# Hybrid transformer layer with forgetting and sparse attention plus SwiGLU feed-forward

A Trainium2 kernel in Tile, and a series of changes to it. Each change is traced through the code, then its result is given.

The kernel keeps tokens on the free axis and splits fp32 matmul operands into a high part (ScalarE copy) and a remainder (VectorE subtract), so that `mm3` sums three matmuls into one PSUM tile. Attention runs as generators that `weave` interleaves: projections of the next head run while `nsa` or `fox` works on the current one. The output projection then writes the residual to DRAM, accumulates its squares in `acc`, and stores seven-product operand forms in `formm` and two parts of `bigm`. The gate/up loop runs 22 times over two sets of four PSUM tiles; `gate_out` and `up_out` drain one set while the next accumulates, and the down projection makes two passes over 44 weight blocks into eight PSUM tiles. The scheduler orders accesses by tracked overlaps, gives each tile a slot of its tag at its first write, and releases it after all of its accessors.

## The inputs

The reference program's inputs, by name, type and shape:

~~~text
x: float32 [1, 512, 2048]
attn_norm: float32 [1, 2048]
w_in: float32 [1, 2048, 5664]
fox_forget_bias: float32 [1, 8]
fox_q_norm: float32 [1, 128]
fox_k_norm: float32 [1, 128]
nsa_q_norm: float32 [1, 128]
cmp_k_norm: float32 [1, 128]
slc_k_norm: float32 [1, 128]
win_k_norm: float32 [1, 128]
cmp_pos_k: float32 [1, 32, 128]
cmp_pos_v: float32 [1, 32, 128]
cmp_w_k: float32 [1, 32, 128, 128]
cmp_w_v: float32 [1, 32, 128, 128]
w_out: float32 [1, 2048, 2048]
ffn_norm: float32 [1, 2048]
w_gate: float32 [1, 2048, 5632]
w_up: float32 [1, 2048, 5632]
w_down: float32 [1, 5632, 2048]
~~~

## The kernel

This version passes the check below.

~~~python
from contextlib import ExitStack
import concourse.bass as bass
import concourse.tile as tile
from concourse import mybir
from concourse._compat import with_exitstack
from concourse.masks import make_identity
F32 = mybir.dt.float32
FR = mybir.dt.float32r
AF = mybir.ActivationFunctionType
OP = mybir.AluOpType
AX = mybir.AxisListType
PSUM = bass.MemoryType.PSUM
P = 128
D = 2048
T = 512
NK = D // P
HD = 128
NH = 8
NB = T // P
DFF = 5632
NF = DFF // P
NJ = NF // 2
NG = 4
HALF = 8
SCALE = HD ** -0.5
EPS = 1e-6
BIG = 1e30
FAR = 1e33
V_FQ, V_FK, V_NQ, V_CK, V_SK, V_WK = range(6)
V_AN = 6
V_FN = V_AN + NK
V_PK = V_FN + NK
V_PV = V_PK + 32
V_N = V_PV + 32
POFF = (0, 128, 384, 768)
TOFF = (0, 512, 1024, 896)
PROD = ((1, 2, 0, 0), (6, 1, 1, 0), (0, 0, 2, 0), (5, 5, 0, 1), (3, 4, 1, 1), (4, 3, 2, 1), (2, 6, 3, 0))
FORM = 2 * 7 * 256
@with_exitstack
def hybrid_layer(ctx: ExitStack, tc: tile.TileContext, xT, vec, ffb, wfg, wfirst, win, cmpw, wout, wgu, wdn, out):
    nc = tc.nc
    pers = ctx.enter_context(tc.tile_pool(name="pers", bufs=1))
    att = ctx.enter_context(ExitStack())
    ctx.enter_context(tc.tile_pool(name="pad", bufs=1, side="right")).tile([P, 16], F32, name="pad")
    wst_ = ctx.enter_context(ExitStack())
    wpl = wst_.enter_context(tc.tile_pool(name="wpl", bufs=1, side="right"))
    oxp = att.enter_context(tc.tile_pool(name="oxp", bufs=1))
    ap_ = att.enter_context(tc.tile_pool(name="att", bufs=1))
    ps = ctx.enter_context(tc.tile_pool(name="ps", bufs=1, space=PSUM))
    nc.scalar.preload_act_table_set("natural_log_exp_and_others")
    vt = pers.tile([P, V_N], F32, name="vt")
    bigm = pers.tile([P, 16 * 2 * T], FR, name="bigm")
    def big(i):
        return bigm[:, i * 2 * T:(i + 1) * 2 * T].rearrange("p (s t) -> p s t", s=2)
    def ftile(name):
        return pers.tile([P, T], F32, tag="f", name=name, bufs=4)
    def split(dst, src, scale=None, neg=None):
        if scale is None:
            nc.scalar.activation(dst[:, 0], src, AF.Copy)
            nc.vector.tensor_tensor(dst[:, 1], src, dst[:, 0].bitcast(F32), op=OP.subtract)
        else:
            nc.scalar.activation(dst[:, 0], src, AF.Copy, scale=scale)
            nc.vector.scalar_tensor_tensor(dst[:, 1], src, scale, dst[:, 0].bitcast(F32),
                                           op0=OP.mult, op1=OP.subtract)
    def load_w(src, name):
        n = src.shape[-1]
        st = wpl.tile([P, HALF * P], F32, tag="ws", name=f"ws_{name}", bufs=3)
        nc.sync.dma_start(st[:, :n], src)
        wp = wpl.tile([P, 2, HALF * P], FR, tag="wp", name=f"wp_{name}", bufs=2)
        split(wp[:, :, :n], st[:, :n])
        return wp
    def mm3(o, lh, ll, rh, rl, start, stop):
        nc.tensor.matmul(o, lh, rh, start=start, stop=False)
        nc.tensor.matmul(o, lh, rl, start=False, stop=False)
        nc.tensor.matmul(o, ll, rh, start=False, stop=stop)
    def run(steps):
        for _ in steps:
            pass
    def weave(main, side, n, m, d=0, r=0):
        done = 0
        for i, _ in enumerate(main):
            while done * (n - d) < (i + 1 - d) * (m - r) and next(side, side) is not side:
                done += 1
        run(side)
    def gemm_steps(o, srcs, mov, name):
        k = 0
        for j, src in enumerate(srcs):
            wp = load_w(src, f"{name}_{j}")
            for kk in range(src.shape[-1] // P):
                s = slice(kk * P, (kk + 1) * P)
                mm3(o, wp[:, 0, s], wp[:, 1, s], mov[k][:, 0, :], mov[k][:, 1, :],
                    k == 0, k == len(mov) - 1)
                k += 1
                yield
        assert k == len(mov)
    def gemm(*args):
        run(gemm_steps(*args))
    nc.scalar.dma_start(vt, vec)
    def v1(i):
        return vt[:, i:i + 1]
    ident = pers.tile([P, P], F32, name="ident")
    make_identity(nc, ident)
    onesf = ftile("onesf")[:, :P]
    nc.vector.memset(onesf, 1.0)
    ones = pers.tile([P, P], FR, name="ones")
    nc.vector.tensor_copy(ones, onesf)
    identr = ap_.tile([P, NH], FR, name="identr")
    nc.vector.tensor_copy(identr, ident[:, :NH])
    def rsqrt(dst, src, n, tmp):
        nc.scalar.activation(dst, src, AF.Ln, scale=1.0 / n, bias=EPS)
        nc.scalar.activation(dst, dst, AF.Exp, scale=-0.5)
        nc.scalar.activation(tmp, dst, AF.Square)
        nc.vector.scalar_tensor_tensor(tmp, src, n * EPS, tmp, op0=OP.add, op1=OP.mult)
        nc.vector.tensor_scalar(tmp, tmp, -0.5 / n, 1.5, op0=OP.mult, op1=OP.add)
        nc.vector.tensor_tensor(dst, dst, tmp, op=OP.mult)
    def colsum(o, src, fr):
        split(fr, src)
        nc.tensor.matmul(o, ones, fr[:, 0], start=True, stop=False)
        nc.tensor.matmul(o, ones, fr[:, 1], start=False, stop=True)
    xg = []
    acc = pers.tile([P, T], F32, name="acc")
    rstd = pers.tile([P, T], F32, name="rstd")
    def row_rstd(name):
        fr = ap_.tile([P, 2, T], FR, tag="fr", name=f"fr_{name}")
        o = ps.tile([P, T], F32, tag="m", name=f"ps_{name}")
        colsum(o, acc, fr)
        rsqrt(rstd, o, float(D), ftile(f"tmp_{name}"))
    E = ap_.tile([P, T], F32, tag="ck", name="E")
    nc.gpsimd.iota(E, pattern=[[-1, T]], base=384, channel_multiplier=1, allow_small_or_imprecise_dtypes=True)
    nc.gpsimd.affine_select(E, E, pattern=[[-1, T]], compare_op=OP.is_ge, fill=FAR, base=384, channel_multiplier=1)
    dc = ap_.tile([P, NB, 32], F32, name="dc")
    nc.gpsimd.iota(dc, pattern=[[P, NB], [-16, 32]], base=-31, channel_multiplier=1, allow_small_or_imprecise_dtypes=True)
    mc = ap_.tile([P, NB, 32], F32, name="mc")
    nc.vector.tensor_scalar(mc, dc, 0.0, None, op0=OP.is_ge)
    nc.gpsimd.affine_select(dc, dc, pattern=[[P, NB], [-16, 32]], compare_op=OP.is_ge, fill=FAR, base=-31, channel_multiplier=1)
    pc = []
    for g in range(2):
        t = ap_.tile([P, NB, 64], F32, name=f"pc{g}")
        nc.vector.memset(t, 0.0)
        pc.append(t)
    gneg = ap_.tile([P, 2], F32, name="gneg")
    nc.vector.tensor_scalar_mul(gneg[:, 0:1], v1(V_FQ), -SCALE)
    nc.vector.tensor_scalar_mul(gneg[:, 1:2], v1(V_NQ), -SCALE)
    nproj = [0]
    def scaled(z, name, early=False):
        t = oxp.tile([P, T], F32, tag="ox", name=f"t_{name}", bufs=16) if early else ftile(f"t_{name}")
        nc.vector.tensor_tensor(t, z, rstd, op=OP.mult)
        return t
    def proj(name):
        z = ps.tile([P, T], F32, tag="g", name=f"ps_{name}", bufs=2)
        i = nproj[0]
        nproj[0] += 1
        yield from gemm_steps(z, [win[i, 0], win[i, 1]], xg, name)
        return scaled(z, name)
    live = {}
    def normed(name, gain, tag, bufs):
        t = yield from proj(name)
        sq = ftile(f"sq_{name}")
        nc.scalar.activation(sq, t, AF.Square)
        yield
        fr = ap_.tile([P, 2, T], FR, tag="fr", name=f"fr_{name}")
        o = ps.tile([P, T], F32, tag="m", name=f"ss_{name}")
        colsum(o, sq, fr)
        yield
        y = ftile(f"y_{name}")
        rsqrt(y, o, float(HD), ftile(f"tmp_{name}"))
        nc.vector.scalar_tensor_tensor(t, t, gain, y, op0=OP.mult, op1=OP.mult)
        r = ap_.tile([P, 2, T], FR, tag=tag, name=name, bufs=bufs)
        split(r, t)
        live[name] = r
    def value(name):
        t = yield from proj(name)
        yield
        o = ps.tile([P, T], F32, tag="t", name=f"vT_{name}", bufs=2)
        for i in range(NB):
            nc.tensor.transpose(o[:, i * P:(i + 1) * P], t[:, i * P:(i + 1) * P], ident)
        r = ap_.tile([P, 2, T], FR, tag="kv", name=name, bufs=5)
        split(r, o)
        live[name] = r
    class Branch:
        def __init__(self, name, q, k, v, nbs, gcol):
            self.name, self.q, self.k, self.v, self.nbs, self.gcol = name, q, k, v, nbs, gcol
        def scores(self):
            name, q, k = self.name, self.q, self.k
            self.p = p = ap_.tile([P, 1280], F32, tag="p", name=f"p_{name}", bufs=2)
            st = ap_.tile([P, 3, NB], F32, tag="st", name=f"st_{name}", bufs=4)
            for i in reversed(range(NB)):
                n = P * (i + 1)
                s = ps.tile([P, T], F32, tag="s", name=f"s_{name}{i}", bufs=2)
                qs = slice(i * P, n)
                mm3(s[:, :n], q[:, 0, qs], q[:, 1, qs], k[:, 0, :n], k[:, 1, :n], True, True)
                pi = p[:, POFF[i]:POFF[i] + n]
                nc.vector.tensor_tensor_reduce(pi, s[:, :n], self.nbs(i), 1.0, 3e38, OP.add, OP.min, st[:, 0, i:i + 1])
                nc.scalar.activation(pi, pi, AF.Exp, scale=-1.0, bias=st[:, 0, i:i + 1], accum_out=st[:, 1, i:i + 1])
                yield
            nc.vector.tensor_scalar_max(st[:, 2], st[:, 1], 1e-30)
            nc.vector.reciprocal(st[:, 2], st[:, 2])
            if self.gcol is not None:
                nc.vector.tensor_tensor(st[:, 2], st[:, 2], gate[:, :, self.gcol], op=OP.mult)
            for i in reversed(range(NB)):
                pi = p[:, POFF[i]:POFF[i] + P * (i + 1)]
                nc.vector.tensor_scalar_mul(pi, pi, st[:, 2, i:i + 1])
        def transposes(self):
            name, p = self.name, self.p
            self.pt = pt = ap_.tile([P, 2, 1280], FR, tag="pt", name=f"pt_{name}")
            for js in ((0,), (1, 3), (2,)):
                b = ps.tile([P, T], F32, tag="t", name=f"pT_{name}{js[0]}", bufs=2)
                o0 = TOFF[js[0]]
                w = 0
                for j in js:
                    for i in range(j, NB):
                        c = TOFF[j] - o0 + (i - j) * P
                        nc.tensor.transpose(b[:, c:c + P], p[:, POFF[i] + j * P:POFF[i] + (j + 1) * P], ident)
                        w += P
                split(pt[:, :, o0:o0 + w], b[:, :w])
                yield
        def pv(self, o, start, stop):
            v, pt = self.v, self.pt
            for n, j in enumerate((0, 1, 3, 2)):
                c = slice(TOFF[j], TOFF[j] + T - j * P)
                vs = slice(j * P, (j + 1) * P)
                mm3(o[:, j * P:], v[:, 0, vs], v[:, 1, vs], pt[:, 0, c], pt[:, 1, c],
                    start and n == 0, stop and n == NB - 1)
                yield
    oT = {}
    def keep(h, o):
        oT[h] = oxp.tile([P, T], F32, tag="ox", name=f"o{h}", bufs=16)
        nc.scalar.activation(oT[h], o, AF.Copy)
    def windows(which, pos):
        for half in range(2):
            if half == 0:
                xb = [ap_.tile([P, 2, T], FR, tag="q", name=f"xb_{which}{hl}", bufs=2) for hl in range(2)]
                xb = [b.rearrange("p g t -> p (g t)") for b in xb]
            else:
                xb = ap_.tile([P, 2, 1280], FR, tag="pt", name=f"xb_{which}")
                xb = [xb[:, hl, :2 * T] for hl in range(2)]
            for g in range(2):
                c = slice(g * T, (g + 1) * T)
                tmp = ftile(f"xt_{which}{half}{g}")
                pv = vt[:, None, pos + 16 * half:pos + 16 * half + 16].to_broadcast([P, 32, 16])
                nc.vector.tensor_tensor(tmp.rearrange("p (n l) -> p n l", l=16),
                                        tokens[which][g].rearrange("p (n l) -> p n l", l=16), pv, op=OP.add)
                nc.scalar.activation(xb[0][:, c], tmp, AF.Copy)
                nc.vector.tensor_tensor(xb[1][:, c], tmp, xb[0][:, c].bitcast(F32), op=OP.subtract)
                yield
            live[which, half] = xb
    def compress(which):
        z = ps.tile([P, 2, P], F32, tag="m", name=f"z_{which}")
        wi = 0 if which == "kc" else 4
        for b in range(8):
            st = oxp.tile([P, T], F32, tag="ox", name=f"ws_{which}{b}", bufs=16)
            nc.sync.dma_start(st, cmpw[wi + b // 2, :, b % 2 * T:(b % 2 + 1) * T])
            wp = ap_.tile([P, 2, T], FR, tag="kv", name=f"wp_{which}{b}", bufs=5)
            split(wp, st)
            for jj in range(4):
                l = 4 * b + jj
                xh, xl = live[which, l // 16]
                m = 64 if l < 16 else 63
                ws = slice(jj * P, (jj + 1) * P)
                at = bass.ds(l, m, step=16)
                nc.tensor.matmul(z[:m], xh[:, at], wp[:, :, ws], start=(l == 0), stop=False)
                nc.tensor.matmul(z[:m, 0], xl[:, at], wp[:, 0, ws], start=False, stop=(l == 31))
                yield
        r = ftile(f"zs_{which}")[:64, :P]
        nc.scalar.activation(r, z[:64, 0], AF.Copy)
        nc.vector.tensor_tensor(r, r, z[:64, 1], op=OP.add)
        if which == "kc":
            zks = ftile("zks")[:64, :P]
            ss = ap_.tile([64, 4], F32, name="ss")
            nc.scalar.activation(zks, r, AF.Square, accum_out=ss[:, 0:1])
            rsqrt(ss[:, 1:2], ss[:, 0:1], float(HD), ss[:, 2:3])
            nc.vector.tensor_scalar_mul(zks, r, ss[:, 1:2])
            yield
            zkT = ps.tile([P, 64], F32, tag="t", name="zkT", bufs=2)
            nc.tensor.transpose(zkT, zks, ident[:64, :64])
            split(Kc, zkT, v1(V_CK))
        else:
            split(Vc, r)
    def compressed(h, q, o):
        g = h // 4
        slope = 2.0 ** -(h + 1)
        s = ps.tile([P, NB, 64], F32, tag="m", name=f"sc{h}")
        gs = slice(32 * g, 32 * g + 32)
        for i in range(NB):
            qs = slice(i * P, (i + 1) * P)
            nc.tensor.matmul(s[:, i, :], q[:, 0, qs], Kc[:, :, gs], start=True, stop=False)
            nc.tensor.matmul(s[:, i, 32:64], q[:, 1, qs], Kc[:, 0, gs], start=False, stop=True)
        t = ap_.tile([P, NB, 32], F32, tag="ct", name=f"ct{h}", bufs=2)
        st = ap_.tile([P, 3, NB], F32, tag="st", name=f"stc{h}", bufs=4)
        nc.vector.scalar_tensor_tensor(t, dc, slope, s[:, :, 0:32], op0=OP.mult, op1=OP.add)
        nc.vector.tensor_tensor(t, t, s[:, :, 32:64], op=OP.add)
        nc.vector.tensor_reduce(st[:, 0], t, axis=AX.X, op=OP.min)
        nc.vector.tensor_tensor(t, t, st[:, 0, :, None].to_broadcast([P, NB, 32]), op=OP.subtract)
        nc.scalar.activation(t, t, AF.Exp, scale=-1.0)
        nc.vector.tensor_tensor(t, t, mc, op=OP.mult)
        nc.vector.tensor_reduce(st[:, 1], t, axis=AX.X, op=OP.add)
        nc.vector.tensor_scalar_max(st[:, 2], st[:, 1], 1e-30)
        nc.vector.reciprocal(st[:, 2], st[:, 2])
        nc.vector.tensor_tensor(st[:, 2], st[:, 2], gate[:, :, 3 * h], op=OP.mult)
        nc.vector.tensor_tensor(pc[g][:, :, gs], t, st[:, 2, :, None].to_broadcast([P, NB, 32]), op=OP.mult)
        yield
        b = ps.tile([P, T], F32, tag="t", name=f"pcT{h}", bufs=2)
        for i in range(NB):
            nc.tensor.transpose(b[:64, i * P:(i + 1) * P], pc[g][:, i, :], ident)
        pt = ap_.tile([P, 2, T], FR, tag="fr", name=f"ptc{h}")
        split(pt[:64], b[:64])
        yield
        mm3(o, Vc[:, 0], Vc[:, 1], pt[:64, 0], pt[:64, 1], False, False)
        yield
    gate = ap_.tile([P, NB, 24], F32, name="gate")
    cumr = ap_.tile([P, 2, T], FR, name="cumr")
    ncq = ap_.tile([P, NB, NH], F32, name="ncq")
    Kc = ap_.tile([P, 2, 64], FR, name="Kc")
    Vc = ap_.tile([64, 2, P], FR, name="Vc")
    tokens = {}
    def gates():
        tp = ps.tile([P, NB, 64], F32, tag="t", name="ps_fgT", bufs=2)
        for i in range(NB):
            nc.tensor.transpose(tp[:, i, :], tokens["fg"][:64, i * P:(i + 1) * P], ident[:64, :64])
        yield
        tf = ftile("tf")[:, :NB * 32].rearrange("p (i c) -> p i c", c=32)
        nc.scalar.activation(tf, tp[:, :, :32], AF.Copy)
        nc.vector.tensor_tensor(tf, tf, tp[:, :, 32:], op=OP.add)
        bf = ap_.tile([P, NH], F32, name="bf")
        nc.sync.dma_start(bf, bass.AP(tensor=ffb.tensor, offset=ffb.offset, ap=[[0, P], [1, NH]]))
        nc.scalar.activation(gate, tf[:, :, 8:32], AF.Exp, scale=-1.0)
        nc.vector.tensor_scalar_add(gate, gate, 1.0)
        nc.vector.reciprocal(gate, gate)
        lf = ap_.tile([P, 3, NB, NH], F32, name="lf")
        nc.vector.tensor_tensor(lf[:, 0], tf[:, :, 0:8], bf[:, None, :].to_broadcast([P, NB, NH]), op=OP.add)
        nc.vector.scalar_tensor_tensor(lf[:, 1], lf[:, 0], -1.0, lf[:, 0], op0=OP.mult, op1=OP.min)
        nc.scalar.activation(lf[:, 1], lf[:, 1], AF.Exp)
        nc.scalar.activation(lf[:, 1], lf[:, 1], AF.Ln, bias=1.0)
        nc.vector.scalar_tensor_tensor(lf[:, 2], lf[:, 0], 0.0, lf[:, 1], op0=OP.min, op1=OP.subtract)
        lfr = ap_.tile([P, 2, NB, NH], FR, name="lfr")
        split(lfr, lf[:, 2])
        tri = ap_.tile([P, T], FR, tag="fr", name="tri")
        trif = ftile("trif")
        nc.vector.memset(trif, 1.0)
        nc.gpsimd.affine_select(trif, trif, pattern=[[1, T]], compare_op=OP.is_ge, fill=0.0, base=0, channel_multiplier=-1)
        nc.vector.tensor_copy(tri, trif)
        yield
        cu = ps.tile([P, T], F32, tag="m", name="ps_cum")
        for j in range(NB):
            for hl in range(2):
                nc.tensor.matmul(cu[:NH, j * P:], lfr[:, hl, j, :], tri[:, :T - j * P],
                                 start=(j == 0 and hl == 0), stop=(j == NB - 1 and hl == 1))
        yield
        cum = ftile("cum")
        nc.vector.tensor_copy(cum[:NH], cu[:NH])
        split(cumr[:NH], cum[:NH])
        yield
        tq = ps.tile([P, NB, NH], F32, tag="t", name="ps_cq", bufs=2)
        for i in range(NB):
            nc.tensor.transpose(tq[:, i, :], cum[:NH, i * P:(i + 1) * P], ident[:NH, :NH])
        nc.vector.tensor_scalar_mul(ncq, tq, -1.0)
    def nsa(h):
        g = h // 4
        q = live.pop(f"qn{h}")
        nb = ap_.tile([P, T], F32, tag="nb", name=f"nb{h}", bufs=2)
        nc.gpsimd.tensor_scalar(nb, E, 2.0 ** -(h + 1), 0.0, op0=OP.mult, op1=OP.add)
        o = ps.tile([P, T], F32, tag="o", name=f"on{h}")
        s, w = [Branch(f"{b}{h}", q, live[f"k{m}{g}"], live[f"v{m}{g}"],
                       lambda i: nb[:, T - P * (i + 1):], 3 * h + c)
                for b, m, c in (("s", "s", 1), ("w", "w", 2))]
        c = compressed(h, q, o)
        yield from s.scores()
        yield from w.scores()
        next(c)
        yield
        yield from s.transposes()
        next(c)
        yield
        yield from s.pv(o, True, False)
        yield from c
        yield from w.transposes()
        yield from w.pv(o, False, True)
        keep(NH + h, o)
    def fox(h):
        q, k, v = [live.pop(f"{m}f{h}") for m in "qkv"]
        b = ps.tile([P, T], F32, tag="m", name=f"ck{h}")
        for hl in range(2):
            nc.tensor.matmul(b, identr[:NH, h:h + 1].to_broadcast([NH, P]), cumr[:NH, hl],
                             start=(hl == 0), stop=(hl == 1))
        ck = ap_.tile([P, T], F32, tag="ck", name=f"ckb{h}")
        nc.scalar.activation(ck, b, AF.Copy)
        yield
        o = ps.tile([P, T], F32, tag="o", name=f"of{h}")
        def nbs(i):
            n = P * (i + 1)
            nb = ap_.tile([P, T], F32, tag="nb", name=f"nbf{h}{i}", bufs=2)
            nc.gpsimd.tensor_scalar(nb[:, :n], ck[:, :n], ncq[:, i, h:h + 1], 1.0, op0=OP.add, op1=OP.mult)
            nc.gpsimd.affine_select(nb[:, n - P:n], nb[:, n - P:n], pattern=[[-1, P]], compare_op=OP.is_ge,
                                    fill=BIG, base=0, channel_multiplier=1)
            return nb[:, :n]
        f = Branch(f"f{h}", q, k, v, nbs, None)
        yield from f.scores()
        yield from f.transposes()
        yield from f.pv(o, True, True)
        keep(h, o)
    def chain(*gens):
        for g in gens:
            yield from g
    def nsa_q(h):
        return normed(f"qn{h}", gneg[:, 1:2], "q", 2)
    def fox_qkv(h):
        yield from normed(f"qf{h}", gneg[:, 0:1], "q", 2)
        yield from normed(f"kf{h}", v1(V_FK), "kv", 5)
        yield from value(f"vf{h}")
    first = [ps.tile([P, T], F32, tag=tag, name=f"ps_first{i}", bufs=n)
             for i, (tag, n) in enumerate((("s", 2), ("s", 2), ("t", 2), ("t", 2), ("o", 1)))]
    for k in range(NK):
        xs = oxp.tile([P, T], F32, tag="ox", name=f"x_{k}", bufs=16)
        nc.sync.dma_start(xs, xT[k])
        ws = oxp.tile([P, T], F32, tag="ox", name=f"w0_{k}", bufs=16)
        nc.sync.dma_start(ws, wfirst[k])
        t = big(k)
        split(t, xs, v1(V_AN + k))
        wp = wpl.tile([P, 2, HALF * P], FR, tag="wp", name=f"w0p_{k}", bufs=2)
        split(wp[:, :, :T], ws)
        if k == 0:
            wst = wpl.tile([P, HALF * P], F32, tag="ws", name="ws_fg", bufs=3)[:, :NK * 32]
            nc.sync.dma_start(wst, wfg)
            wst = wst.rearrange("p (k c) -> p k c", c=32)
            wf = wpl.tile([P, NK, 2, 32], FR, tag="wp", name="wf", bufs=2)
            nc.scalar.activation(wf[:, :, 0], wst, AF.Copy)
            nc.vector.tensor_tensor(wf[:, :, 1], wst, wf[:, :, 0].bitcast(F32), op=OP.subtract)
        for j in range(4):
            c = slice(j * P, (j + 1) * P)
            mm3(first[j], wp[:, 0, c], wp[:, 1, c], t[:, 0], t[:, 1], k == 0, k == NK - 1)
        for hl in range(2):
            nc.tensor.matmul(first[4][:64], wf[:, k], t[:, hl], start=(k == 0 and hl == 0),
                             stop=(k == NK - 1 and hl == 1))
        if k == 0:
            nc.scalar.activation(acc, xs, AF.Square)
        else:
            sq = ftile(f"sq{k}")
            nc.scalar.activation(sq, xs, AF.Square)
            nc.vector.tensor_tensor(acc, acc, sq, op=OP.add)
        xg.append(t)
    ks0 = normed("ks0", v1(V_SK), "kv", 5)
    next(ks0)
    row_rstd("r1")
    def unload():
        for j, which in enumerate(("kc", "vc")):
            tokens[which] = []
            for g in range(2):
                tokens[which].append(scaled(first[2 * j + g], f"{which}{g}", True))
                yield
        fg = oxp.tile([P, T], F32, tag="ox", name="fg", bufs=16)
        nc.vector.tensor_tensor(fg[:64], first[4][:64], rstd[:64], op=OP.mult)
        tokens["fg"] = fg
        yield
    N, NS, F, FS = 18, 26, 53, 12
    weave(ks0, unload(), N, 5, 9)
    weave(value("vs0"), windows("kc", V_PK), N - 1, 4, 4)
    weave(normed("kw0", v1(V_WK), "kv", 5), chain(compress("kc"), windows("vc", V_PV)), N, 37)
    weave(value("vw0"), compress("vc"), N - 1, 32)
    weave(nsa_q(0), gates(), N, 4, 2)
    for h in range(3):
        weave(nsa_q(h + 1), nsa(h), N, NS, 7, 17)
    weave(normed("ks1", v1(V_SK), "kv", 5), nsa(3), N, NS, 7, 17)
    run(value("vs1"))
    run(normed("kw1", v1(V_WK), "kv", 5))
    run(value("vw1"))
    run(nsa_q(4))
    for h in range(4, 7):
        weave(nsa_q(h + 1), nsa(h), N, NS, 7, 17)
    weave(chain(normed("qf0", gneg[:, 0:1], "q", 2), normed("kf0", v1(V_FK), "kv", 5)), nsa(7), 2 * N, NS, 6)
    run(value("vf0"))
    for h in range(NH - 1):
        weave(fox_qkv(h + 1), fox(h), F, FS, 4, 0)
    last = fox(NH - 1)
    order = list(range(NH, 2 * NH)) + list(range(NH))
    om = []
    for i, h in enumerate(order[:-1]):
        t = big(i)
        split(t, oT[h])
        om.append(t)
    run(last)
    t = big(NK - 1)
    split(t, oT[NH - 1])
    om.append(t)
    att.close()
    ffp = ctx.enter_context(tc.tile_pool(name="ffp", bufs=1, reuse_waits="tile"))
    dr = ctx.enter_context(tc.tile_pool(name="dr", bufs=1, space=bass.MemoryType.DRAM))
    x1d = [dr.tile([P, T], F32, name=f"x1d{n}") for n in range(NK)]
    ad = [dr.tile([P, 2, T], F32, name=f"ad{j}") for j in range(NJ)]
    formm = ffp.tile([P, 6 * FORM], FR, name="formm")
    def cut(m, at, n):
        return m[:, at:at + n]
    where = [(formm, i * FORM) for i in range(6)] + [(bigm, 0), (bigm, 3 * FORM)]
    forms = [cut(m, at, FORM).rearrange("p (s f t) -> p s f t", s=2, f=7) for m, at in where]
    def make_forms(pair, raw):
        nc.vector.tensor_tensor(raw[:, 3:5], raw[:, 7:8].to_broadcast([P, 2, 256]), raw[:, 0:3:2], op=OP.subtract)
        nc.vector.tensor_tensor(raw[:, 5], raw[:, 4], raw[:, 0], op=OP.subtract)
        nc.vector.tensor_tensor(raw[:, 6], raw[:, 5], raw[:, 1], op=OP.add)
        split(forms[pair].rearrange("p s f t -> p s (f t)"), raw[:, 0:7].rearrange("p f t -> p (f t)"))
    for m in range(NK):
        pair, second = m // 2, m % 2
        n = pair + HALF * second
        z = ps.tile([P, T], F32, tag="g", name=f"po{n}", bufs=2)
        steps = gemm_steps(z, [wout[n, 0], wout[n, 1]], om, f"o{n}")
        if m == NK - 1:
            for _ in range(4):
                next(steps)
            make_forms(HALF - 2, late)
        run(steps)
        xr = ftile(f"xr{n}")
        nc.sync.dma_start(xr, xT[n])
        t = ftile(f"x1_{n}")
        nc.vector.tensor_tensor(t, z, xr, op=OP.add)
        nc.scalar.dma_start(x1d[n], t)
        if not second:
            raw = ffp.tile([P, 8, 256], F32, tag="r", name=f"raw{pair}", bufs=2)
        nc.scalar.activation(raw[:, 1:3] if second else raw[:, 0:8:7], t.rearrange("p (h t) -> p h t", h=2), AF.Copy,
                             scale=v1(V_FN + n))
        sq = xr
        nc.scalar.activation(sq, t, AF.Square)
        if m == 0:
            nc.vector.tensor_copy(acc, sq)
        else:
            nc.vector.tensor_tensor(acc, acc, sq, op=OP.add)
        if second:
            if pair == HALF - 2:
                late = raw
            else:
                make_forms(pair, raw)
    cnt = [0, 0]
    wst_.close()
    fpl = ctx.enter_context(tc.tile_pool(name="fpl", bufs=1, side="right", reuse_waits="tile"))
    def ctile(name):
        return fpl.tile([P, 2, T], F32, tag="c", name=name, bufs=4)
    spare = [ctile(f"c_{i}") for i in range(4)]
    def group(src):
        i = cnt[0]
        cnt[0] += 1
        pool, tag, bufs = (ffp, "r", 2) if i % 3 else (fpl, "r0", 1)
        r = pool.tile([P, 8, 256], F32, tag=tag, name=f"r{i}", bufs=bufs)
        w = cut(bigm, FORM * (1 + i % 2), FORM).rearrange("p (s f c) -> p s f c", s=2, f=7)
        nc.sync.dma_start(r[:, 0:4].rearrange("p f c -> p (f c)"), src)
        nc.vector.tensor_tensor(r[:, 4:6], r[:, 1:3], r[:, 0:1].to_broadcast([P, 2, 256]), op=OP.add)
        nc.vector.tensor_tensor(r[:, 6], r[:, 4], r[:, 2], op=OP.add)
        nc.vector.tensor_tensor(r[:, 7], r[:, 6], r[:, 3], op=OP.add)
        split(w.rearrange("p s f c -> p s (f c)"), r[:, 1:8].rearrange("p f c -> p (f c)"))
        return w
    def evict(q, name):
        c = spare.pop() if spare else ctile(f"c_{name}")
        live[name] = c
        e = ftile(f"e_{name}")
        s1, v = e[:, 0:256], e[:, 256:512]
        u = c[:, 0, 256:512]
        nc.scalar.activation(s1, q[2][:, 0:256], AF.Copy)
        nc.vector.tensor_tensor(c[:, 0].rearrange("p (h t) -> p h t", h=2), q[0].rearrange("p (h t) -> p h t", h=2),
                                s1[:, None, :].to_broadcast([P, 2, 256]), op=OP.add)
        yield
        nc.vector.tensor_tensor(v, q[2][:, 256:512], u, op=OP.subtract)
        nc.vector.tensor_tensor(c[:, 1].rearrange("p (h t) -> p h t", h=2), q[1].rearrange("p (h t) -> p h t", h=2),
                                v[:, None, :].to_broadcast([P, 2, 256]), op=OP.add)
        yield
        nc.vector.tensor_tensor(u, u, q[1][:, 256:512], op=OP.subtract)
        nc.vector.tensor_tensor(u, q[3][:, 0:256], u, op=OP.add)
    def row_rstd2(os):
        fr = big(15)
        split(fr, acc)
        tmp = ftile("tmp_r2")
        for h, o in enumerate(os):
            c = slice(h * 256, (h + 1) * 256)
            for hl in range(2):
                nc.tensor.matmul(o, ones, fr[:, hl, c], start=False, stop=(hl == 1), skip_group_check=True)
            rsqrt(rstd[:, c], o, float(D), tmp[:, c])
    def gate_out(j, q):
        yield from evict(q, f"g{j}")
        g = live[f"g{j}"]
        nc.vector.tensor_tensor(g, g, rstd[:, None, :].to_broadcast([P, 2, T]), op=OP.mult)
        nc.scalar.activation(g, g, AF.Silu)
        yield
    def up_out(j, q):
        yield from evict(q, f"u{j}")
        g, u = live.pop(f"g{j}"), live.pop(f"u{j}")
        nc.vector.tensor_tensor(u, u, g, op=OP.mult)
        nc.scalar.dma_start(ad[j], u)
        yield
    SETS = (("s", "s", "t", "o"), ("g", "g", "m", "t"))
    BUFS = {"s": 2, "t": 2, "g": 2, "o": 1, "m": 1}
    pending = iter(())
    for j in range(NJ):
        for which in range(2):
            q = [ps.tile([P, T], F32, tag=tag, name=f"q{which}{j}_{i}", bufs=BUFS[tag])
                 for i, tag in enumerate(SETS[which])]
            for g in range(NG):
                w = group(wgu[which, j, g])
                for kk in range(2):
                    k = 2 * g + kk
                    a = forms[k]
                    cs = slice(kk * P, (kk + 1) * P)
                    for fa, fb, b, h in PROD:
                        o = q[b][:, h * 256:(h + 1) * 256]
                        for n, (wp, xp) in enumerate(((0, 0), (0, 1), (1, 0))):
                            nc.tensor.matmul(o, w[:, wp, fb, cs], a[:, xp, fa], start=(k == 0 and h == 0 and n == 0),
                                             stop=(k == HALF - 1 and n == 2), skip_group_check=True)
                if j == 0 and which == 1 and g == 1:
                    row_rstd2([sets[0][3][:, 256:512], q[3][:, 256:512]])
                next(pending, None)
            run(pending)
            sets = [q]
            pending = (up_out if which else gate_out)(j, q)
    def wdown(p, k):
        st = fpl.tile([P, HALF * P], F32, tag="c", name=f"wd{p}_{k}", bufs=4)
        wp = cut(formm, (p * NF + k) % 6 * 4 * T, 4 * T).rearrange("p (s c) -> p s c", s=2)
        nc.sync.dma_start(st, wdn[p, k])
        split(wp, st)
        return wp
    def adown(p, k):
        if k % 2 == 0:
            live["a"] = ffp.tile([P, 2, T], F32, tag="r", name=f"a{p}_{k}", bufs=2)
            nc.sync.dma_start(live["a"], ad[k // 2])
        t = cut(formm, 24 * T + (p * NF + k) % 9 * 2 * T, 2 * T).rearrange("p (s t) -> p s t", s=2)
        split(t, live["a"][:, k % 2])
        return t
    for p in range(2):
        z = [ps.tile([P, T], F32, tag=tag, name=f"pd{p}{i}", bufs=BUFS[tag])
             for i, tag in enumerate(SETS[0] + SETS[1])]
        def finish(n):
            m = p * HALF + n
            if n % 4 == 0:
                live["x"] = fpl.tile([P, 4, T], F32, tag="r0", name=f"x1r{m}", bufs=1)
                for i in range(4):
                    nc.sync.dma_start(live["x"][:, i], x1d[m + i])
            y = ftile(f"y{m}")
            nc.vector.tensor_tensor(y, z[n], rstd, op=OP.mult)
            nc.vector.tensor_tensor(y, y, live["x"][:, n % 4], op=OP.add)
            nc.sync.dma_start(out[m], y)
        def block(ks, parts, last=False):
            wa = []
            for k in ks:
                wp = wdown(p, k)
                wa.append((k, wp, adown(p, k)))
                if p == 0:
                    next(pending, None)
            for ns in parts:
                for k, wp, a in wa:
                    for n in ns:
                        c = slice(n * P, (n + 1) * P)
                        mm3(z[n], wp[:, 0, c], wp[:, 1, c], a[:, 0], a[:, 1], k == 0, k == NF - 1)
                if last:
                    for n in ns:
                        finish(n)
        halves = [range(4), range(4, HALF)]
        block((0, 1), halves)
        for k in range(2, NF - 4, 2):
            block((k, k + 1), [range(HALF)])
        run(pending)
        if p == 0:
            block(range(NF - 4, NF - 2), [range(HALF)])
            block(range(NF - 2, NF), halves, True)
        else:
            block(range(NF - 4, NF), [(n,) for n in range(HALF)], True)
def _tiles(w, np):
    k, n = w.shape
    w = w.reshape(2, k // (2 * P), P, n // P, P)
    return np.ascontiguousarray(w.transpose(3, 0, 2, 1, 4)).reshape(n // P, 2, P, -1)
def _blocks(w, np):
    w = w.reshape(2, NG, 2, P, -1, 2, P)
    w = np.stack([w[0, ..., 1, :], w[0, ..., 0, :], w[1, ..., 1, :], w[1, ..., 0, :]])
    return np.ascontiguousarray(w.transpose(4, 1, 3, 0, 2, 5)).reshape(-1, NG, P, 4 * 2 * P)
def kernel(x, attn_norm, w_in, fox_forget_bias, fox_q_norm, fox_k_norm, nsa_q_norm, cmp_k_norm, slc_k_norm,
           win_k_norm, cmp_pos_k, cmp_pos_v, cmp_w_k, cmp_w_v, w_out, ffn_norm, w_gate, w_up, w_down):
    import numpy as np
    import concourse.bacc as bacc
    from concourse.bass_utils import run_bass_kernel_spmd
    def f(a):
        return np.asarray(a)[0]
    wi = f(w_in)
    cut = {}
    at = 0
    for name, width in (("qf", 1024), ("kf", 1024), ("vf", 1024), ("ff", 8), ("qn", 1024), ("kc", 256), ("vc", 256),
                        ("ks", 256), ("vs", 256), ("kw", 256), ("vw", 256), ("gt", 24)):
        cut[name] = at
        at += width
    names = []
    for g in range(2):
        names += [(m, g) for m in ("ks", "vs", "kw", "vw")] + [("qn", 4 * g + r) for r in range(4)]
    for h in range(NH):
        names += [("qf", h), ("kf", h), ("vf", h)]
    cols = [wi[:, cut[m] + P * i:cut[m] + P * (i + 1)] for m, i in names]
    fg = np.concatenate([wi[:, cut["ff"]:cut["ff"] + 8], wi[:, cut["gt"]:cut["gt"] + 24]], axis=1)
    vec = np.concatenate(
        [np.stack([f(a) for a in (fox_q_norm, fox_k_norm, nsa_q_norm, cmp_k_norm, slc_k_norm, win_k_norm)], axis=1),
         f(attn_norm).reshape(NK, P).T, f(ffn_norm).reshape(NK, P).T, f(cmp_pos_k).T, f(cmp_pos_v).T], axis=1)
    wo = f(w_out).reshape(2, NH * P, D)[::-1].reshape(D, D)
    cw = [f(w).reshape(4, 8, P, P).transpose(0, 2, 1, 3).reshape(4, P, 8 * P) for w in (cmp_w_k, cmp_w_v)]
    wd = f(w_down).reshape(NF, P, 2, HALF * P).transpose(2, 0, 1, 3)
    arrays = {
        "xT": f(x).T.reshape(NK, P, T),
        "vec": vec,
        "ffb": f(fox_forget_bias),
        "wfg": fg.reshape(NK, P, 32).transpose(1, 0, 2).reshape(P, NK * 32),
        "wfirst": wi[:, cut["kc"]:cut["kc"] + 4 * P].reshape(NK, P, 4 * P),
        "win": _tiles(np.concatenate(cols, axis=1), np),
        "cmpw": np.concatenate(cw, axis=0),
        "wout": _tiles(wo, np),
        "wgu": np.stack([_blocks(f(w_gate), np), _blocks(f(w_up), np)]),
        "wdn": wd,
    }
    arrays = {n: np.ascontiguousarray(a) for n, a in arrays.items()}
    nc = bacc.Bacc("TRN2", target_bir_lowering=False, num_devices=1)
    args = [nc.dram_tensor(n, a.shape, mybir.dt.from_np(a.dtype), kind="ExternalInput").ap()
            for n, a in arrays.items()]
    args.append(nc.dram_tensor("out", (NK, P, T), F32, kind="ExternalOutput").ap())
    with tile.TileContext(nc) as tc:
        hybrid_layer(tc, *args)
    r = run_bass_kernel_spmd(nc, [arrays], core_ids=[0])
    y = r.results[0]["out"]
    return np.ascontiguousarray(y.reshape(D, T).T)[None]
~~~

## The check

Each version is built for the chip and then run in the instruction-level simulator with its race detector on. The run must end, and the outputs must be finite and agree with the reference within bounds. A version can fail by a data race (a PSUM bank conflict among them), a semaphore race, a deadlock, NaN or inf, wrong values, a read of memory that it has not written, or a refusal by the build. The simulator fills memory that was never written with NaN and refuses most reads of bytes that still belong to an earlier tile. Tile gives a tile its slot at its first write; tiles of one tag take their slots in the order in which the code first writes them, while other ready work may be reordered; a deadlock over slots is found when the kernel is built.

## Change 1, to the kernel above

~~~diff
--- before.py
+++ after.py
@@ -41,7 +41,6 @@
     nc = tc.nc
     pers = ctx.enter_context(tc.tile_pool(name="pers", bufs=1))
     att = ctx.enter_context(ExitStack())
-    ctx.enter_context(tc.tile_pool(name="pad", bufs=1, side="right")).tile([P, 16], F32, name="pad")
     wst_ = ctx.enter_context(ExitStack())
     wpl = wst_.enter_context(tc.tile_pool(name="wpl", bufs=1, side="right"))
     oxp = att.enter_context(tc.tile_pool(name="oxp", bufs=1))
~~~

The change deletes the right-side pool `pad` and its one 64-byte-per-partition tile, so `wpl` and later `fpl` are placed without it. Two things are to be checked: whether no instruction reads or writes the `pad` tile, and whether `fpl` tiles at their new addresses wait for the last accesses to the `wpl` tiles they overlie.

The deleted line calls `.tile([P, 16], F32, name="pad")` and binds the result to no variable, so the tile has no name that an instruction could take as an operand. `wst_`, `wpl` and `fpl` are defined without reference to it. Every instruction keeps its operands, and the right-side base moves to the edge of the memory.

`wpl` has three `"ws"` slots of 4096 bytes and two `"wp"` slots of 8192 bytes, 28672 bytes per partition. `fpl` has four `"c"` slots of 4096 bytes and one `"r0"` slot of 8192 bytes, 24576 in all. Both pools begin at the same edge, so every `fpl` byte lies over a `wpl` byte. The last `wpl` readers are the `split` calls and matmuls of `gemm_steps` for `m == NK - 1`, traced before `wst_.close()`. The first `fpl` write is the DMA of `group` with `i = 0`, traced after it. A tile's release depends on all its accessors, and a write over its bytes waits for that release, so the DMA follows the old readers.

Verdict: it passes the check.

Result: the version passed the check.

## Change 2, to the kernel above

~~~diff
--- before.py
+++ after.py
@@ -586,6 +586,8 @@
     pending = iter(())
     for j in range(NJ):
         for which in range(2):
+            if j == 0 and which == 1:
+                next(pending)
             q = [ps.tile([P, T], F32, tag=tag, name=f"q{which}{j}_{i}", bufs=BUFS[tag])
                  for i, tag in enumerate(SETS[which])]
             for g in range(NG):
@@ -615,47 +617,34 @@
         if k % 2 == 0:
             live["a"] = ffp.tile([P, 2, T], F32, tag="r", name=f"a{p}_{k}", bufs=2)
             nc.sync.dma_start(live["a"], ad[k // 2])
-        t = cut(formm, 24 * T + (p * NF + k) % 9 * 2 * T, 2 * T).rearrange("p (s t) -> p s t", s=2)
+        t = cut(formm, (p * NF + k) % 21 * 2 * T, 2 * T).rearrange("p (s t) -> p s t", s=2)
         split(t, live["a"][:, k % 2])
         return t
     for p in range(2):
         z = [ps.tile([P, T], F32, tag=tag, name=f"pd{p}{i}", bufs=BUFS[tag])
              for i, tag in enumerate(SETS[0] + SETS[1])]
-        def finish(n):
+        for k in range(0, NF, 2):
+            wa = []
+            for kk in (k, k + 1):
+                wp = wdown(p, kk)
+                wa.append((kk, wp, adown(p, kk)))
+                if kk == 0 and p == 0:
+                    next(pending)
+            order = [(x, n) for h in range(2) for x in wa for n in range(4 * h, 4 * h + 4)]
+            if 0 < k < NF - 2:
+                order = [(x, n) for x in wa for n in range(HALF)]
+            for (kk, wp, a), n in order:
+                c = slice(n * P, (n + 1) * P)
+                mm3(z[n], wp[:, 0, c], wp[:, 1, c], a[:, 0], a[:, 1], kk == 0, kk == NF - 1)
+            run(pending)
+        for n in range(HALF):
             m = p * HALF + n
-            if n % 4 == 0:
-                live["x"] = fpl.tile([P, 4, T], F32, tag="r0", name=f"x1r{m}", bufs=1)
-                for i in range(4):
-                    nc.sync.dma_start(live["x"][:, i], x1d[m + i])
+            xr = ftile(f"x1r{m}")
+            nc.sync.dma_start(xr, x1d[m])
             y = ftile(f"y{m}")
             nc.vector.tensor_tensor(y, z[n], rstd, op=OP.mult)
-            nc.vector.tensor_tensor(y, y, live["x"][:, n % 4], op=OP.add)
+            nc.vector.tensor_tensor(y, y, xr, op=OP.add)
             nc.sync.dma_start(out[m], y)
-        def block(ks, parts, last=False):
-            wa = []
-            for k in ks:
-                wp = wdown(p, k)
-                wa.append((k, wp, adown(p, k)))
-                if p == 0:
-                    next(pending, None)
-            for ns in parts:
-                for k, wp, a in wa:
-                    for n in ns:
-                        c = slice(n * P, (n + 1) * P)
-                        mm3(z[n], wp[:, 0, c], wp[:, 1, c], a[:, 0], a[:, 1], k == 0, k == NF - 1)
-                if last:
-                    for n in ns:
-                        finish(n)
-        halves = [range(4), range(4, HALF)]
-        block((0, 1), halves)
-        for k in range(2, NF - 4, 2):
-            block((k, k + 1), [range(HALF)])
-        run(pending)
-        if p == 0:
-            block(range(NF - 4, NF - 2), [range(HALF)])
-            block(range(NF - 2, NF), halves, True)
-        else:
-            block(range(NF - 4, NF), [(n,) for n in range(HALF)], True)
 def _tiles(w, np):
     k, n = w.shape
     w = w.reshape(2, k // (2 * P), P, n // P, P)
~~~

The change advances `gate_out` once before the first up set, rotates `adown` over all of `formm`, and rewrites the down-projection loop and its output step. Two things are to be checked: whether each `wdown` and `adown` slice of `formm` stays intact until its last matmul, and whether the `z` tiles can get slots while `up_out` still has reads of `q` to come.

`wdown` fills 2048 elements of `formm` from `(p * NF + k) % 6 * 4 * T`; `adown` now fills 1024 from `(p * NF + k) % 21 * 2 * T`. At `p = 0` the first pass writes `wdown(0, 0)` to 0–2047, `adown(0, 0)` to 0–1023, `wdown(0, 1)` to 2048–4095 and `adown(0, 1)` to 1024–2047, all before the first `mm3`. Overlapping writes keep code order, so activations replace both parts of weight block 0. For `n` from 0 to 3, `wp[:, 0, c]` then holds activation columns, and `z[n]` gains sums of squares on its diagonal. The same rotation clashes again later: `wdown(0, 11)` at 10240–12287 erases `adown(0, 10)` at 10240–11263.

`next(pending)` at `kk == 0` finishes the reads of `q[0]`. The remaining reads, of `q[1]` to `q[3]`, stand in `run(pending)`, after the matmuls into `z[4]` to `z[7]`. They are VectorE work on `q`, `c` and `e`, with no operand from `z`, so they proceed while those tiles wait. The build closes no circle, and the down projection is wrong.

Verdict: it gives wrong values.

Result: the version gave wrong values.

~~~text
output 0 (1, 512, 2048): relative error 1.442e+03 (under 2e-2 is asked for); farthest at (0, 136, 136): 710977.8125 for -7.275932312011719
~~~

## Change 3, to the kernel above

~~~diff
--- before.py
+++ after.py
@@ -545,7 +545,7 @@
         split(w.rearrange("p s f c -> p s (f c)"), r[:, 1:8].rearrange("p f c -> p (f c)"))
         return w
     def evict(q, name):
-        c = spare.pop() if spare else ctile(f"c_{name}")
+        c = fpl.tile([P, 2, T], F32, tag="c", name=f"c_{name}", bufs=4)
         live[name] = c
         e = ftile(f"e_{name}")
         s1, v = e[:, 0:256], e[:, 256:512]
~~~

The change makes `evict` allocate a new tag-`"c"` tile on every call, leaving the four tiles in `spare` created but unused. Two things are to be checked: whether the unwritten `spare` tiles occupy no slot of tag `"c"`, and whether four slots suffice for the tiles of `gate_out`, `up_out` and `wdown` in their order of first write.

`spare` is filled by four `ctile` calls, and `evict` was the code that popped and wrote those tiles. A tile takes its slot at its first write, not at the `tile()` call. The four unwritten tiles therefore hold none of the four `"c"` slots.

First writes of the tag now run `c_g0`, `c_u0`, `c_g1`, `c_u1` and so on. `c_g{j}` is last read by `nc.vector.tensor_tensor(u, u, g, op=OP.mult)` in `up_out`, and `c_u{j}` by the DMA to `ad[j]`. `run(pending)` drains `up_out(j, q)` before `gate_out` of `j + 1` is created, so two tiles are in use at a time.

In the first down block the order becomes `c_g21`, `wd0_0`, `c_u21`, `wd0_1`, then `wd0_2`. Each `wd` tile is last read by its own `split`, which needs its DMA and the earlier matmuls on the `formm` bytes it overwrites. `wd0_2` can thus take the slot of `wd0_0` while `c_g21` and `c_u21` are still held for the last step of `up_out`. Four slots suffice.

Verdict: it passes the check.

Result: the version passed the check.

## Change 4, on top of change 3

~~~diff
--- before.py
+++ after.py
@@ -41,14 +41,12 @@
     nc = tc.nc
     pers = ctx.enter_context(tc.tile_pool(name="pers", bufs=1))
     att = ctx.enter_context(ExitStack())
-    ctx.enter_context(tc.tile_pool(name="pad", bufs=1, side="right")).tile([P, 16], F32, name="pad")
     wst_ = ctx.enter_context(ExitStack())
     wpl = wst_.enter_context(tc.tile_pool(name="wpl", bufs=1, side="right"))
     oxp = att.enter_context(tc.tile_pool(name="oxp", bufs=1))
     ap_ = att.enter_context(tc.tile_pool(name="att", bufs=1))
     ps = ctx.enter_context(tc.tile_pool(name="ps", bufs=1, space=PSUM))
     nc.scalar.preload_act_table_set("natural_log_exp_and_others")
-    vt = pers.tile([P, V_N], F32, name="vt")
     bigm = pers.tile([P, 16 * 2 * T], FR, name="bigm")
     def big(i):
         return bigm[:, i * 2 * T:(i + 1) * 2 * T].rearrange("p (s t) -> p s t", s=2)
@@ -95,6 +93,7 @@
         assert k == len(mov)
     def gemm(*args):
         run(gemm_steps(*args))
+    vt = pers.tile([P, V_N], F32, name="vt")
     nc.scalar.dma_start(vt, vec)
     def v1(i):
         return vt[:, i:i + 1]
@@ -121,7 +120,7 @@
     acc = pers.tile([P, T], F32, name="acc")
     rstd = pers.tile([P, T], F32, name="rstd")
     def row_rstd(name):
-        fr = ap_.tile([P, 2, T], FR, tag="fr", name=f"fr_{name}")
+        fr = big(15) if name == "r2" else ap_.tile([P, 2, T], FR, tag="fr", name=f"fr_{name}")
         o = ps.tile([P, T], F32, tag="m", name=f"ps_{name}")
         colsum(o, acc, fr)
         rsqrt(rstd, o, float(D), ftile(f"tmp_{name}"))
@@ -529,15 +528,15 @@
     cnt = [0, 0]
     wst_.close()
     fpl = ctx.enter_context(tc.tile_pool(name="fpl", bufs=1, side="right", reuse_waits="tile"))
-    def ctile(name):
-        return fpl.tile([P, 2, T], F32, tag="c", name=name, bufs=4)
-    spare = [ctile(f"c_{i}") for i in range(4)]
+    def hl_tile():
+        cnt[1] += 1
+        return cut(bigm, FORM * (2 - cnt[1] % 2), FORM)
     def group(src):
         i = cnt[0]
         cnt[0] += 1
         pool, tag, bufs = (ffp, "r", 2) if i % 3 else (fpl, "r0", 1)
         r = pool.tile([P, 8, 256], F32, tag=tag, name=f"r{i}", bufs=bufs)
-        w = cut(bigm, FORM * (1 + i % 2), FORM).rearrange("p (s f c) -> p s f c", s=2, f=7)
+        w = hl_tile().rearrange("p (s f c) -> p s f c", s=2, f=7)
         nc.sync.dma_start(r[:, 0:4].rearrange("p f c -> p (f c)"), src)
         nc.vector.tensor_tensor(r[:, 4:6], r[:, 1:3], r[:, 0:1].to_broadcast([P, 2, 256]), op=OP.add)
         nc.vector.tensor_tensor(r[:, 6], r[:, 4], r[:, 2], op=OP.add)
@@ -560,16 +559,9 @@
         yield
         nc.vector.tensor_tensor(u, u, q[1][:, 256:512], op=OP.subtract)
         nc.vector.tensor_tensor(u, q[3][:, 0:256], u, op=OP.add)
-    def row_rstd2(os):
-        fr = big(15)
-        split(fr, acc)
-        tmp = ftile("tmp_r2")
-        for h, o in enumerate(os):
-            c = slice(h * 256, (h + 1) * 256)
-            for hl in range(2):
-                nc.tensor.matmul(o, ones, fr[:, hl, c], start=False, stop=(hl == 1), skip_group_check=True)
-            rsqrt(rstd[:, c], o, float(D), tmp[:, c])
     def gate_out(j, q):
+        if j == 0:
+            row_rstd("r2")
         yield from evict(q, f"g{j}")
         g = live[f"g{j}"]
         nc.vector.tensor_tensor(g, g, rstd[:, None, :].to_broadcast([P, 2, T]), op=OP.mult)
@@ -581,11 +573,13 @@
         nc.vector.tensor_tensor(u, u, g, op=OP.mult)
         nc.scalar.dma_start(ad[j], u)
         yield
-    SETS = (("s", "s", "t", "o"), ("g", "g", "m", "t"))
+    SETS = (("s", "s", "t", "t"), ("g", "g", "o", "m"))
     BUFS = {"s": 2, "t": 2, "g": 2, "o": 1, "m": 1}
     pending = iter(())
     for j in range(NJ):
         for which in range(2):
+            if j == 0 and which == 1:
+                next(pending)
             q = [ps.tile([P, T], F32, tag=tag, name=f"q{which}{j}_{i}", bufs=BUFS[tag])
                  for i, tag in enumerate(SETS[which])]
             for g in range(NG):
@@ -599,15 +593,12 @@
                         for n, (wp, xp) in enumerate(((0, 0), (0, 1), (1, 0))):
                             nc.tensor.matmul(o, w[:, wp, fb, cs], a[:, xp, fa], start=(k == 0 and h == 0 and n == 0),
                                              stop=(k == HALF - 1 and n == 2), skip_group_check=True)
-                if j == 0 and which == 1 and g == 1:
-                    row_rstd2([sets[0][3][:, 256:512], q[3][:, 256:512]])
                 next(pending, None)
             run(pending)
-            sets = [q]
             pending = (up_out if which else gate_out)(j, q)
     def wdown(p, k):
         st = fpl.tile([P, HALF * P], F32, tag="c", name=f"wd{p}_{k}", bufs=4)
-        wp = cut(formm, (p * NF + k) % 6 * 4 * T, 4 * T).rearrange("p (s c) -> p s c", s=2)
+        wp = hl_tile()[:, :2 * HALF * P].rearrange("p (s c) -> p s c", s=2)
         nc.sync.dma_start(st, wdn[p, k])
         split(wp, st)
         return wp
~~~

The change removes `pad`, moves `vt`, computes the second norm by `row_rstd("r2")` in `gate_out`, reorders `SETS`, and gives `group` and `wdown` two alternating `bigm` regions through `hl_tile`. Two things are to be checked: whether every `wdown` slice survives until its last matmul in every `block`, and whether the `"m"` slot passes from `row_rstd` to the up set's `q[3]` without a circular wait.

`hl_tile` returns elements 3584–7167 of `bigm` on odd counts and 7168–10751 on even ones. The 22 × 2 × 4 = 176 calls of `group` leave the count even, so `wdown` uses the first region for even `k` and the second for odd `k`. Blocks of two `k` fit. As in the version it starts from, the second pass ends with `block(range(NF - 4, NF), [(n,) for n in range(HALF)], True)`, which calls `wdown` for 40, 41, 42 and 43 before any `mm3`. The `split` for 42 overwrites the slice of 40, and that for 43 the slice of 41. `wa` then has four entries over two weight slices: the activations of 40 and 41 meet the weights of 42 and 43. Output tiles 8 to 15 take these sums.

`next(pending)` before the up set runs `row_rstd("r2")`, so `ps_r2` is first written in `"m"` before the up set's `q[3]`. Its readers are the `AF.Ln` and one `scalar_tensor_tensor` in `rsqrt`, which need `acc` and `ones` and no up tile. The slot passes on without a circle, and the build goes through to wrong values.

Verdict: it gives wrong values.

Result: the version gave wrong values.

~~~text
output 0 (1, 512, 2048): relative error 1.956e-01 (under 2e-2 is asked for); farthest at (0, 196, 1661): -15.033721923828125 for 8.81901741027832
~~~
